# A change to a kernel

A Trainium2 kernel in raw Bass. Each change is traced through the code before it is run; then its result is given, and at the end why.

## The inputs

From the reference program:

~~~python
D_MODEL = 1024
BATCH = 1
SEQ = 256
DEPTH = 1
CHUNK = 64
Q_BLOCK = 128
A_HEADS = 8
A_HEAD_DIM = 64
A_WIDTH = A_HEADS * A_HEAD_DIM
IDX_HEADS = 8
IDX_DIM = 64
IDX_TOPK_MAX = 256
B_HEADS = 4
B_QK_DIM = 64
B_V_DIM = 128
B_QK_WIDTH = B_HEADS * B_QK_DIM
B_WIDTH = B_HEADS * B_V_DIM
MIX_WIDTH = A_WIDTH + B_WIDTH
IN_WIDTH = 3 * A_WIDTH + IDX_HEADS * IDX_DIM + IDX_DIM + IDX_HEADS + 2 * B_QK_WIDTH + 2 * B_WIDTH
REL_BUCKETS = 32
REL_MAX_DIST = 128
N_EXPERTS = 32
TOP_K = 4
D_FF = 1024
SWIGLU_LIMIT = 7.0
SWIGLU_ALPHA = 1.702
ROPE_BASE = 10000.0
RMS_EPS = 1e-5
LN_EPS = 1e-6
kernel_name = "hybrid_dsa_retention_moe_block"
_drawn_inputs = setup_inputs
def setup_inputs(seed: int = 0) -> dict:
    key = jax.random.key(seed)
    ks = jax.random.split(key, 16)
    f32 = jnp.float32
    def nrm(k, shape, scale):
        return jax.random.normal(k, shape, f32) * scale
    return {
        "x": nrm(ks[0], (BATCH, SEQ, D_MODEL), 1.0),
        "norm1_gain": 1.0 + nrm(ks[1], (DEPTH, D_MODEL), 0.02),
        "w_in": nrm(ks[2], (DEPTH, D_MODEL, IN_WIDTH), D_MODEL ** -0.5),
        "rel_bias": nrm(ks[3], (REL_BUCKETS, A_HEADS), 0.5),
        "idx_k_ln_gain": 1.0 + nrm(ks[4], (DEPTH, IDX_DIM), 0.02),
        "idx_k_ln_bias": nrm(ks[5], (DEPTH, IDX_DIM), 0.02),
        "ret_gn_gain": 1.0 + nrm(ks[6], (DEPTH, B_WIDTH), 0.02),
        "w_out": nrm(ks[7], (DEPTH, MIX_WIDTH, D_MODEL), MIX_WIDTH ** -0.5),
        "norm2_gain": 1.0 + nrm(ks[8], (DEPTH, D_MODEL), 0.02),
        "w_router": nrm(ks[9], (DEPTH, D_MODEL, N_EXPERTS), D_MODEL ** -0.5),
        "b_router": nrm(ks[10], (DEPTH, N_EXPERTS), 0.01),
        "w_mlp1": nrm(ks[11], (DEPTH, N_EXPERTS, D_MODEL, 2 * D_FF), D_MODEL ** -0.5),
        "b_mlp1": nrm(ks[12], (DEPTH, N_EXPERTS, 2 * D_FF), 0.01),
        "w_mlp2": nrm(ks[13], (DEPTH, N_EXPERTS, D_FF, D_MODEL), D_FF ** -0.5),
        "b_mlp2": nrm(ks[14], (DEPTH, N_EXPERTS, D_MODEL), 0.01),
        "final_gain": 1.0 + nrm(ks[15], (D_MODEL,), 0.02),
    }
def setup_inputs(seed=0):
    import zlib
    import numpy as np
    out = dict(_drawn_inputs(seed))
    spreads = {}
    factors = {'b_mlp1': 8.0, 'b_mlp2': 8.0, 'final_gain': 2.863}
    for name, (base, spread) in spreads.items():
        noise = np.random.default_rng([zlib.crc32(name.encode()), seed]).standard_normal(out[name].shape)
        drawn = base * np.exp(spread * noise) if base else spread * noise
        out[name] = jnp.asarray(drawn.astype(out[name].dtype))
    for name, factor in factors.items():
        out[name] = (out[name] * factor).astype(out[name].dtype)
    return out
~~~

## The kernel

This version passes the check below. Parts that the changes do not touch are left out, as marked.

~~~python
import numpy as np
import concourse.bass as bass
from concourse import mybir
from contextlib import ExitStack
F32 = mybir.dt.float32
BF16 = mybir.dt.bfloat16
I32 = mybir.dt.int32
ALU = mybir.AluOpType
ACT = mybir.ActivationFunctionType
AX = mybir.AxisListType
P = 128
D = 1024
S = 256
TT = S // P
KD = D // P
CH = 64
AH, DH = 8, 64
BH, BV = 4, 128
TOPK_KEYS = 64
NE, TOPK, FF = 32, 4, 1024
SLOTS = 64
# ... lines 22 to 28 left out
FAR = 1024.0
# ... lines 30 to 34 left out
def constants():
    ident = np.eye(P, dtype=np.float32)
# ... lines 37 to 46 left out
    before = (np.arange(P)[:, None] < np.arange(P)[None, :]).astype(np.float32)
    ones = np.ones((P, P), np.float32)
    slot = np.tile(np.arange(SLOTS, dtype=np.float32), (P, 1))
    pick = (np.arange(P)[:, None] % NE == np.arange(NE)[None, :]).astype(np.float32)
# ... lines 51 to 54 left out
def hybrid_block(nc, x, norm1_gain, w_in, rel_bias, idx_k_ln_gain, idx_k_ln_bias, ret_gn_gain, w_out,
# ... lines 56 to 58 left out
    with ctx:
        def sb(name, shape, dt=F32):
            return ctx.enter_context(nc.sbuf_tensor(name, shape, dt))
        def sem(name):
            return ctx.enter_context(nc.semaphore(name))
        w1r = sb("w1r", [P, 16, 2048])
        w2r = sb("w2r", [P, 4, 2048])
        acc = sb("acc", [P, TT, D])
        h2 = sb("h2", [P, TT, D])
        arena = sb("arena", [P, 5888])
        bias3 = sb("bias3", [96, 3072], BF16)
        small = sb("small", [P, 224])
        ident, slotn, pick = small[:, 0:128], small[:, 128:192], small[:, 192:224]
        sel_z = sb("sel_z", [96, 2, SLOTS], BF16)
# ... lines 73 to 80 stand in the diff
        one_ready = sem("one_ready"); zeros_ready = sem("zeros_ready")
        n_sweeps = sb("n_sweeps", [1, 1], I32)
        def carve(region, at, shape):
            n = int(np.prod(shape))
            v = region[:, at:at + n]
            if len(shape) == 2:
                v = v.rearrange("p (a b) -> p a b", a=shape[0])
            if len(shape) == 3:
                v = v.rearrange("p (a b c) -> p a b c", a=shape[0], b=shape[1])
            return v
        w2flat = w2r[:, :, :].rearrange("p a b -> p (a b)")
        low = w1r[:, 8:12, :].rearrange("p a b -> p (a b)")
        high = w1r[:, 12:16, :].rearrange("p a b -> p (a b)")
# ... lines 94 to 109 left out
        wout = carve(low, 0, [KD, D])
        qaT, kaT = carve(high, 0, [4, S]), carve(high, 1024, [4, S])
# ... lines 112 to 120 stand in the diff
        L = carve(arena, 2048, [AH, KW])
        bsrc = carve(arena, 2048, [3072])
        gain_rows, ln_rows = carve(arena, 1620, [P]), carve(arena, 1748, [P])
        kiT = carve(arena, 5120, [S])
        zeros = carve(arena, 5120, [S])
        kiw = carve(arena, 5376, [TT, 72])
        kin = carve(arena, 5520, [TT, P])
        x2T = carve(arena, 2048, [KD, S])
        lg, lw = carve(arena, 5120, [TT, 40]), carve(arena, 5200, [TT, 40])
# ... lines 130 to 136 stand in the diff
        hgT = carve(arena, 1280, [2, 4, P])
        glu, lin, sig = (carve(arena, 2304 + 512 * i, [512]) for i in range(3))
        ysb = carve(arena, 3840, [2, 512])
        gT = carve(arena, 4864, [2, S])
        actT = carve(arena, 5376, [4, P])
        fgb = w1r[:, 0, 0:1024]
# ... lines 143 to 149 stand in the diff
        bias_in = sem("bias_in"); bias_ready = sem("bias_ready"); bias_hi = sem("bias_hi"); bias_left = sem("bias_left"); bias_mid = sem("bias_mid"); pool_chain = sem("pool_chain")
        squared = sem("squared"); ms_ready = sem("ms_ready"); root_ready = sem("root_ready")
# ... lines 152 to 154 left out
        rank_first = sem("rank_first"); ranked = sem("ranked")
# ... lines 156 to 161 left out
        idx_mm = sem("idx_mm"); idx_relu = sem("idx_relu"); idx_added = sem("idx_added")
# ... lines 163 to 167 left out
        va_sb = sem("va_sb")
        log_mm = sem("log_mm"); log_sb = sem("log_sb"); nmax_ready = sem("nmax_ready")
        exp_done = sem("exp_done"); p_norm = sem("p_norm"); p_tr = sem("p_tr"); pT_act = sem("pT_act"); pT_dve = sem("pT_dve")
        pv_done = sem("pv_done"); mixA_sb = sem("mixA_sb")
        half_mm = sem("half_mm"); out_mm = sem("out_mm"); x2_ready = sem("x2_ready")
        h2_ready = sem("h2_ready"); x2_tr = sem("x2_tr"); x2T_act = sem("x2T_act"); x2T_dve = sem("x2T_dve"); wr_ready = sem("wr_ready"); route_mm = sem("route_mm")
        top_ready = sem("top_ready"); ex_done = sem("ex_done"); chosen_ready = sem("chosen_ready")
# ... lines 175 to 181 stand in the diff
        hg_sb = sem("hg_sb"); hg_tr = sem("hg_tr"); hgT_sb = sem("hgT_sb")
        z_read = sem("z_read"); glu_ready = sem("glu_ready");
# ... lines 184 to 192 left out
        w1_v = w_mlp1[0].rearrange("e (c p i a) f -> e c i p (a f)", c=2, p=P, i=2)
# ... lines 194 to 197 left out
        def _(sp):
            def load_win(c):
                if c >= 4:
                    sp.wait_ge(proj_done, c - 2)
                sp.dma_start(win[c % 4], win_v[:, :, CHUNK_COL[c]:CHUNK_COL[c] + 512]).then_inc(win_in[c % 4], 16)
            def load_w1(e, i, pair):
                sp.dma_start(w1r[:, 2 * pair:2 * pair + 2, :].rearrange("p a f -> p (a f)"), w1_v[e, i // 2, i % 2]).then_inc(w1_in[pair], 16)
            def load_w2(e, c):
                sp.dma_start(w2r[:, 2 * c:2 * c + 2, :].rearrange("p a f -> p (a f)"), w2_v[e, c]).then_inc(w2_in[c], 16)
            sp.dma_start(acc[:, 0, :], x_v[:, 0]).then_inc(x_in[0], 16)
            sp.dma_start(acc[:, 1, :], x_v[:, 1]).then_inc(x_in[1], 16)
            sp.dma_start(wki, win_v[:, :, 2048:2120]).then_inc(wki_in, 16)
            load_win(0)
            sp.dma_start(bsrc[0:32, 0:2048], b_mlp1[0]).then_inc(bias_in, 16)
            sp.dma_start(bsrc[0:32, 2048:3072], b_mlp2[0]).then_inc(bias_in, 16)
            load_win(1)
# ... lines 214 to 226 stand in the diff
            sp.wait_ge(L_ready, 4)
            sp.wait_ge(qkbT_tr, 2)
# ... lines 229 to 235 left out
            sp.dma_start(wout[:, 0:4], w_out[0].rearrange("(k p) n -> p k n", p=P)[:, 0:4]).then_inc(wout_in, 16)
            sp.wait_ge(log_mm, 4)
# ... lines 238 to 251 stand in the diff
                    load_w1(e, i, 4 * par + i)
            def next_w2(base, e):
# ... lines 254 to 284 left out
            sp.dma_start(fgb, final_gain.rearrange("(a d) -> a d", a=1).to_broadcast((P, D))).then_inc(fg_in, 16)
# ... lines 286 to 290 left out
        def _(pool):
            chain = [0]
            def link(ins):
                chain[0] += 1
                ins.then_inc(pool_chain, 1)
                pool.wait_ge(pool_chain, chain[0])
            for half in (slice(0, 64), slice(64, 128)):
                pool.dma_start(ln_rows[0:1, half], idx_k_ln_gain).then_inc(ln_in, 16)
# ... lines 299 to 304 stand in the diff
            raw = qkb.rearrange("p t (g n) -> p t g n", n=32)
            for dst, which in ((xcos, 0), (xsin, 1)):
                for tt in range(TT):
                    tab = rot[:, which, tt:tt + 1, :].to_broadcast((P, 16, 32))
# ... lines 309 to 313 left out
            nc.gpsimd.tensor_tensor(q4[:, :, 1, :], c4[:, :, 1, :], s4[:, :, 0, :], ALU.add).then_inc(rotated, 1)
            pool.wait_ge(relT_out, 16)
            pool.wait_ge(bias_ready, 1)
            t = rel_dram.tensor
            pool.dma_start(L[:, :, 0:P], bass.AP(t, S - 1, [[REL - 1, P], [P * REL, AH], [1, P]])).then_inc(relb_in, 16)
            pool.dma_start(L[:, :, P:KW], bass.AP(t, P - 1, [[REL - 1, P], [P * REL, AH], [1, S]])).then_inc(relb_in, 16)
# ... lines 320 to 326 left out
        def _(act):
# ... lines 328 to 330 left out
            act.dma_start(gain_rows[12:20, :], norm2_gain[0].rearrange("(k p) -> k p", p=P)).then_inc(gain_in, 16)
# ... lines 332 to 334 left out
            for t in range(TT):
# ... lines 336 to 338 left out
                nc.scalar.activation(square, acc[:, t, :], ACT.Square, accum_out=st[:, t:t + 1]).then_inc(squared, 1)
# ... lines 340 to 369 left out
            nc.scalar.activation(qbT, ps[:, 4, :].rearrange("p (h n) -> p h n", h=2), ACT.Copy).then_inc(qkbT_sb, 1)
            act.wait_ge(qkbT_tr, 2)
            nc.scalar.activation(kbT, ps[:, 5, :].rearrange("p (h n) -> p h n", h=2), ACT.Copy).then_inc(qkbT_sb, 1)
            act.wait_ge(row_mm, 1)
            nc.scalar.activation(rstd_row, ps[:, 6, 0:S], ACT.Copy).then_inc(row_sb, 1)
            act.wait_ge(bias_left, 1)
            nc.scalar.activation(bias3[32:64, :], bsrc[32:64, :], ACT.Copy).then_inc(bias_mid, 1)
            act.wait_ge(bias_left, 2)
            nc.scalar.activation(bias3[64:96, :], bsrc[64:96, :], ACT.Copy).then_inc(bias_ready, 1)
# ... lines 379 to 382 left out
            nc.scalar.activation(qaT[:, 2:4, :], ps[:, 3, :].rearrange("p (g n) -> p g n", g=2), ACT.Copy).then_inc(qa_act, 1)
# ... lines 384 to 391 left out
            def pT_out(h):
                act.wait_ge(p_tr, h + 1)
                if h >= 4:
                    act.wait_ge(pv_done, (h - 4) // 2 + 1)
                nc.scalar.activation(pT[:, h % 4, :], ps[:, 4 + h % 2, 0:KW], ACT.Copy).then_inc(pT_act, 1)
# ... lines 397 to 399 left out
            for t in range(TT):
                nc.scalar.activation(va[:, t, :], ps[:, 2 + t, :], ACT.Copy, scale=st[:, 6 + t:7 + t]).then_inc(va_sb, 1)
            for h in range(0, AH, 2):
                pT_out(h)
            nc.scalar.activation(spare[:, 0:1], spare[:, 1:2], ACT.Sqrt)
# ... lines 405 to 411 stand in the diff
                    act.wait_ge(squared, 2 + 2 * t + c)
                nc.scalar.activation(x2n[:, 0:512], acc[:, t, 512 * c:512 * c + 512], ACT.Square,
                                     accum_out=st[:, 100 + 2 * t + c:101 + 2 * t + c]).then_inc(squared, 1)
            def root2(t):
                act.wait_ge(first_half, t + 1)
# ... lines 417 to 441 stand in the diff
                    act.wait_ge(act_ready, base + e)
                nc.scalar.activation(sig, glu, ACT.Sigmoid, scale=1.702).then_inc(sig_ready, 1)
            def take_act(base, e):
                act.wait_ge(act_tr, base + e + 1)
                nc.scalar.activation(actT, ps[:, 7, :].rearrange("p (c n) -> p c n", c=4), ACT.Copy).then_inc(actT_sb, 1)
            def take_y(base, e, par):
# ... lines 448 to 451 left out
                nc.scalar.activation(ysb[hi:hi + 64, 1, :], ps[hi:hi + 64, 5, :], ACT.Copy).then_inc(y_sb, 1)
            def take_gT(half_base, m):
                act.wait_ge(gT_tr, half_base + m + 1)
                nc.scalar.activation(gT, ps[:, 6, :].rearrange("p (a n) -> p a n", a=2), ACT.Copy).then_inc(gT_sb, 1)
            def step(base, hb, m, par, first=False, last=False):
                e = 2 * m + par
# ... lines 458 to 464 stand in the diff
                    take_gT(hb, m)
                if last and par == 1:
# ... lines 467 to 474 stand in the diff
                    step(base, hb, m, 0)
                    step(base, hb, m, 1)
                m = NE // 2 - 1
                step(base, hb, m, 0)
# ... lines 479 to 485 stand in the diff
                with act.Fori(1, n) as r:
                    sweep(act.snap(r * NE), act.snap(r * (NE // 2)))
# ... lines 488 to 495 left out
        def _(dve):
            v = nc.vector
            chain = [0]
            def link(ins):
                chain[0] += 1
                ins.then_inc(dve_chain, 1)
                dve.wait_ge(dve_chain, chain[0])
# ... lines 503 to 506 left out
            v.tensor_copy(cols[:, 0:20], ps[:, 2, 384:404]).then_inc(cols_sb, 1)
            dve.wait_ge(cols_sb, 1)
            for g in range(4):
                t, k = g // 2, 4 * (g % 2)
                dve.wait_ge(xt_done, g + 1)
                v.tensor_tensor(hT[:, k:k + 4, P * t:P * t + P], ps[:, 4 + g, :].rearrange("p (k n) -> p k n", k=4),
                                cols[:, k:k + 4].rearrange("p (k a) -> p k a", a=1).to_broadcast((P, 4, P)),
                                ALU.mult).then_inc(hT_ready, 1)
# ... lines 515 to 528 left out
            v.tensor_scalar(st[:, 26:28], mv[:, :, 1], LN_EPS, None, ALU.add).then_inc(ms_ready, 1)
            dve.wait_ge(root_ready, 2)
            link(v.reciprocal(st[:, 30:32], st[:, 28:30]))
            for t in range(TT):
                v.tensor_scalar(kin[:, t, :].rearrange("p (a n) -> p a n", a=2),
                                kiw[:, t, 0:64].rearrange("p (a n) -> p a n", a=1).to_broadcast((P, 2, 64)),
                                mv[:, t, 0:1], st[:, 30 + t:31 + t], ALU.subtract, ALU.mult).then_inc(kin_ready, 1)
            for t in range(TT):
# ... lines 537 to 542 stand in the diff
            v.tensor_scalar(kiT, ps[:, 4, 0:S], cols[:, LNG:LNG + 1], cols[:, LNB:LNB + 1], ALU.mult, ALU.add).then_inc(kiT_sb, 1)
            for h in range(AH):
# ... lines 545 to 552 left out
                ins.then_inc(idx_added, 1)
                dve.wait_ge(idx_added, h + 1)
# ... lines 555 to 568 left out
            v.tensor_scalar(left[:, 0:P], left[:, 0:P], -3.2e38, MASKED, ALU.is_gt, ALU.mult).then_inc(mask_ready, 1)
            v.tensor_scalar(left[:, P:KW], left[:, P:KW], -3.2e38, MASKED, ALU.is_gt, ALU.mult).then_inc(mask_ready, 1)
            dve.wait_ge(bias_hi, 1)
# ... lines 572 to 580 stand in the diff
                link(v.reciprocal(gb[:, t, :], gb[:, t, :]))
                v.scalar_tensor_tensor(gb[:, t, :], ps[:, t, :], st[:, 6 + t:7 + t], gb[:, t, :], ALU.mult, ALU.mult).then_inc(g_silu, 1)
            dve.wait_ge(dec_in, 16)
            for h in range(BH):
                dve.wait_ge(ret_s, h // 2 + 1)
                v.tensor_tensor(sT[:, h, :], ps[:, 4 + h, 0:KW], dec[:, h, :], ALU.mult).then_inc(sT_sb, 1)
# ... lines 587 to 595 left out
            v.tensor_scalar(st[:, 80:88], gm[:, :, 1], LN_EPS, None, ALU.add).then_inc(ms_ready, 1)
            dve.wait_ge(root_ready, 3)
            link(v.reciprocal(st[:, 80:88], st[:, 88:96]))
            for t in range(TT):
# ... lines 600 to 604 left out
                v.tensor_tensor(yb[:, t, :], yb[:, t, :], gb[:, t, :], ALU.mult).then_inc(yb_ready, 1)
            dve.wait_ge(proj_done, 7)
            dve.wait_ge(row_sb, 1)
            for b in range(2):
                v.tensor_tensor(kaT[:, 2 * b:2 * b + 2, :], ps[:, b, :].rearrange("p (g n) -> p g n", g=2),
                                rstd_row.rearrange("p (a n) -> p a n", a=1).to_broadcast((P, 2, S)), ALU.mult).then_inc(ka_sb, 1)
            for b in range(2):
                dve.wait_ge(ob_tr, b + 1)
                v.tensor_tensor(mixT[:, 4 + 2 * b:6 + 2 * b, :], ps[:, 6 + b, :].rearrange("p (k n) -> p k n", k=2),
                                cols[:, GN + 2 * b:GN + 2 * b + 2].rearrange("p (k a) -> p k a", a=1).to_broadcast((P, 2, S)),
                                ALU.mult).then_inc(mixB_sb, 1)
            for h in range(AH):
# ... lines 617 to 619 left out
                v.scalar_tensor_tensor(L[:, h, P:KW], ps[:, 4 + h % 4, P:KW], st[:, 99:100], L[:, h, P:KW], ALU.mult, ALU.add).then_inc(log_sb, 1)
# ... lines 621 to 623 left out
                v.tensor_scalar(st[:, 16 + 2 * h:18 + 2 * h], st[:, 16 + 2 * h:18 + 2 * h], -1.0, None, ALU.mult).then_inc(nmax_ready, 1)
            for h in range(AH):
# ... lines 626 to 628 left out
                v.tensor_scalar(L[:, h, P:KW], L[:, h, P:KW], st[:, 49 + 2 * h:50 + 2 * h], None, ALU.mult).then_inc(p_norm, 1)
            def pT_out(h):
                dve.wait_ge(p_tr, h + 1)
# ... lines 632 to 640 left out
            def residual(t, c):
                dve.wait_ge(out_mm, 2 * t + c + 1)
                sl = acc[:, t, 512 * c:512 * c + 512]
                v.tensor_tensor(sl, ps[:, 2 * t + c, :], sl, ALU.add).then_inc(x2_ready, 1)
            def half2(t):
                dve.wait_ge(squared, 3 + 2 * t)
                v.tensor_scalar(st[:, 104 + t:105 + t], st[:, 100 + 2 * t:101 + 2 * t], 1.0 / D, RMS_EPS, ALU.mult, ALU.add).then_inc(first_half, 1)
# ... lines 648 to 665 stand in the diff
                v.tensor_scalar(chosen[:, t, :], lw[:, t, 0:NE], -3.2e38, None, ALU.is_lt).then_inc(chosen_ready, 1)
# ... lines 667 to 692 stand in the diff
            choose(1)
            place(1, rank_mm, 1)
            def gates():
                for t in range(TT):
                    dve.wait_ge(ex_done, t + 1)
                    link(v.reciprocal(st[:, 20 + t:21 + t], st[:, 10 + t:11 + t]))
# ... lines 699 to 719 stand in the diff
                for t in range(TT):
                    for which in range(2):
                        at = 64 * (par ^ which)
# ... lines 723 to 729 left out
            def swiglu(base, e, zb, free=True):
# ... lines 731 to 736 left out
                v.tensor_scalar(l3, z[:, :, :, 1], 7.0, -7.0, ALU.min, ALU.max).then_inc(z_read, 1)
                dve.wait_ge(z_read, base + e + 1)
                v.scalar_tensor_tensor(lin, lin, 1.0, glu, ALU.add, ALU.mult).then_inc(prod_ready, 1)
                dve.wait_ge(prod_ready, base + e + 1)
                dve.wait_ge(sig_ready, base + e + 1)
                v.tensor_tensor(lin, lin, sig, ALU.mult).then_inc(act_ready, 1)
# ... lines 743 to 749 left out
            def step(base, hb, m, par, first=False, last=False):
                e = 2 * m + par
                if not (last and par == 1):
                    one_hot(base, e + 1, 1 - par, free=not (first and par == 0))
                if not (first and par == 0):
# ... lines 755 to 760 stand in the diff
                    if par == 1:
                        gated_one_hot(base, hb, e + 1, m + 1, 0)
# ... lines 763 to 774 stand in the diff
                    step(base, hb, m, 1)
                m = NE // 2 - 1
                step(base, hb, m, 0)
                step(base, hb, m, 1, last=True)
                swiglu(base, NE - 1, 2)
                add_back(hb, NE // 2 - 1, 0)
                add_back(hb, NE // 2 - 1, 1, bank=0)
# ... lines 782 to 784 left out
            with dve.If(n > 1):
                with dve.Fori(1, n) as r:
                    v.tensor_scalar(rank[:, :, :], rank[:, :, :], -float(SLOTS), None, ALU.add).then_inc(shifted, 1)
# ... lines 788 to 791 left out
            for t in range(TT):
                dve.wait_ge(fin_sq, t + 1)
                v.tensor_scalar(st[:, 2 + t:3 + t], st[:, t:t + 1], 1.0 / D, RMS_EPS, ALU.mult, ALU.add).then_inc(fin_ms, 1)
                dve.wait_ge(fin_root, t + 1)
                link(v.reciprocal(st[:, 6 + t:7 + t], st[:, 4 + t:5 + t]))
                v.scalar_tensor_tensor(res[:, t, :], acc[:, t, :], st[:, 6 + t:7 + t], fgb, ALU.mult, ALU.mult).then_inc(res_ready, 1)
        @block.tensor
        def _(pe):
            mm = nc.tensor.matmul
# ... lines 801 to 872 left out
            for which in range(2):
                for g in range(2):
                    for t in range(TT):
                        at = 256 * which + 128 * g
# ... lines 877 to 883 stand in the diff
            pe.wait_ge(qkbT_sb, 2)
            pe.wait_ge(row_sb, 1)
# ... lines 886 to 925 left out
            for t in range(TT):
                for k in range(KD):
                    ins = mm(ps[:, 2 + t, :], hT[:, k, P * t:P * t + P], win[C_VA % 4][:, k, :], start=(k == 0), stop=(k == KD - 1))
                    if k % 4 == 1:
# ... lines 930 to 937 stand in the diff
            ins.then_inc(half_mm, 1)
            def values(g):
# ... lines 940 to 950 left out
            for g in range(4):
                for h in (2 * g, 2 * g + 1):
                    pe.wait_ge(p_norm, h + 1)
                    pe.wait_ge(log_sb, AH)
# ... lines 955 to 958 left out
                    ins.then_inc(p_tr, 1)
# ... lines 960 to 963 left out
            def project(t, c, ks=range(4)):
                for k in ks:
                    ins = mm(ps[:, 2 * t + c, :], mixT[:, k, P * t:P * t + P], wout[:, k, 512 * c:512 * c + 512], start=False, stop=(k == 3))
                if k == 3:
# ... lines 968 to 975 stand in the diff
                    if k == 0:
# ... lines 977 to 991 stand in the diff
            project(1, 0)
            x2_T(0, 1)
            project(1, 1, range(0, 2))
            pe.wait_ge(wr_ready, 1)
            route(0)
# ... lines 997 to 1012 stand in the diff
                                 h2[:, t, :].rearrange("p (j c q) -> p c j q", j=4, c=2)[:, c],
# ... lines 1014 to 1030 stand in the diff
                for n in range(2):
                    for c in range(2):
                        at = 1024 * c + 512 * n
# ... lines 1034 to 1036 left out
            def act_T(base, e):
                pe.wait_ge(act_ready, base + e + 1)
                pe.wait_ge(hgT_sb, base + hgT_until(e))
# ... lines 1040 to 1044 left out
            def down(base, e, par, free=True, tail=False):
# ... lines 1046 to 1048 left out
                for c in range(2):
                    at = 64 * (par ^ c)
                    mm(ps[at:at + 64, 4 + c, :], sel_y[:, par, :], bias3[:, 2048 + 512 * c:2560 + 512 * c], start=True, stop=False)
                for k in range(8):
                    if k % 4 == 0:
                        pe.wait_ge(w2_in[k // 4], 16 * base + 16 * (e + 1))
                    for c in range(2):
                        at = 64 * (par ^ c)
# ... lines 1057 to 1064 left out
            def scatter(base, hb, j, t, bank=4):
# ... lines 1066 to 1070 left out
                for c in range(2):
                    ins = mm(ps[:, bank + c, :], gT[:, c, P * t:P * t + P], ysb[:, c, :], start=True, stop=True)
# ... lines 1073 to 1079 stand in the diff
                ins.then_inc(gT_tr, 1)
            def step(base, hb, m, par, first=False, last=False):
                e = 2 * m + par
# ... lines 1083 to 1091 stand in the diff
                    if par == 0 and not first:
                        pe.wait_ge(gT_sb, hb + m)
                    gather(base, e + 1, 1 - par)
                z_rows(base, lap, 2, par)
                if par == 1 and not first:
                    scatter(base, hb, m - 1, 0)
                z_rows(base, lap, 3, par)
                if not tail:
                    gather_T(base, e + 1)
                z_rows(base, lap, 4, par)
                if par == 1 and not first:
                    scatter(base, hb, m - 1, 1)
                z_rows(base, lap, 5, par)
                if not head:
                    act_T(base, e - 1)
                z_rows(base, lap, 6, par)
                if par == 1:
                    gates_T(base, hb, m)
                z_rows(base, lap, 7, par)
                if not head:
                    if par == 1 and not first:
                        pe.wait_ge(added[1], hb + m)
                    down(base, e - 1, 1 - par, free=not (first and par == 1), tail=tail)
# ... lines 1115 to 1125 stand in the diff
                    step(base, hb, m, 0)
                    step(base, hb, m, 1)
                m = NE // 2 - 1
                step(base, hb, m, 0)
                step(base, hb, m, 1, last=True)
                down(base, NE - 1, 1)
                scatter(base, hb, NE // 2 - 1, 0)
                scatter(base, hb, NE // 2 - 1, 1, bank=0)
# ... lines 1134 to 1155 left out
~~~

## The check

Each version is built for the chip and then run in the instruction-level simulator with its race detector on. The run must end, and the outputs must be finite and agree with the reference within bounds. A version can fail by a data race, a semaphore race, a deadlock, NaN or inf, wrong values, a read of memory that it has not written, or a refusal by the build. The simulator fills memory that was never written with NaN and refuses most reads of bytes that still belong to an earlier tile.

## Change 1, to the kernel above

~~~diff
--- before.py
+++ after.py
@@ -73,8 +73,8 @@
         sel_y = sb("sel_y", [96, 2, SLOTS], BF16)
         rank = sb("rank", [P, TT, NE])
         gate = sb("gate", [P, TT, NE])
-        cols = sb("cols", [P, 22])
-        G1, GN, G2, LNG, LNB = 0, 8, 12, 20, 21
+        cols = sb("cols", [P, 30])
+        G1, GN, G2, LNG, LNB, GQ = 0, 8, 12, 20, 21, 22
         br = sb("br", [P, NE])
         st = sb("st", [P, 112])
         spare = sb("spare", [P, 3])
@@ -112,9 +112,6 @@
         rstd_row = carve(high, 2048, [S])
         pT = carve(high, 4096, [4, KW])
         va = carve(high, 5632, [TT, 512])
-        g2b = carve(high, 6656, [D])
-        before, ones = carve(high, 7680, [P]), carve(high, 7808, [P])
-        wr = carve(high, 7936, [KD, NE])
         mixT = carve(arena, 0, [KD, S])
         wki = carve(arena, 0, [KD, 72])
         relT, onehot, relb = carve(arena, 576, [REL]), carve(arena, 1088, [REL]), carve(arena, 1600, [AH])
@@ -130,7 +127,10 @@
         largest = carve(arena, 5432, [TT, 8])
         chosen, ex = carve(arena, 5280, [TT, NE]), carve(arena, 5344, [TT, NE])
         top8, top4 = carve(arena, 5408, [TT, 8]), carve(arena, 5424, [TT, TOPK])
-        x2n = carve(arena, 4096, [1024])
+        x2n = carve(arena, 4096, [512])
+        wr = carve(arena, 4608, [KD, NE])
+        before, ones = carve(arena, 5456, [P]), carve(arena, 5584, [P])
+        gain_q = carve(arena, 5760, [2, 4])
         onehotP = carve(arena, 0, [2, TT, SLOTS])
         gated = carve(arena, 256, [TT, 2, 128])
         hg = carve(arena, 768, [512])
@@ -143,7 +143,7 @@
         res = w1r[:, 1:2, :].rearrange("p a (t d) -> p (a t) d", t=TT)
         ps = ctx.enter_context(nc.psum_tensor("ps", [P, 8, 512], F32))
         x_in = [sem(f"x_in{t}") for t in range(TT)]; cols_sb = sem("cols_sb"); small_in = sem("small_in"); rel_in = sem("rel_in"); gain_in = sem("gain_in"); ln_in = sem("ln_in"); rot_in = sem("rot_in")
-        wki_in = sem("wki_in"); dec_in = sem("dec_in"); late_in = sem("late_in")
+        wki_in = sem("wki_in"); dec_in = sem("dec_in"); br_in = sem("br_in"); gq_in = sem("gq_in"); gq_sb = sem("gq_sb"); rank_in = sem("rank_in"); wr_in = sem("wr_in"); sel_first = sem("sel_first")
         win_in = [sem(f"win_in{i}") for i in range(4)]
         wout_in = sem("wout_in")
         relT_out = sem("relT_out"); relb_in = sem("relb_in")
@@ -175,7 +175,6 @@
         rank_mm = sem("rank_mm"); count_mm = sem("count_mm"); sweeps_ready = sem("sweeps_ready")
         dve_chain = sem("dve_chain")
         w1_in = [sem(f"w1_in{i}") for i in range(8)]
-        w1_first = sem("w1_first")
         w2_in = [sem(f"w2_in{i}") for i in range(2)]
         w1_used = sem("w1_used"); w2_used = sem("w2_used")
         p_ready = sem("p_ready"); gated_ready = sem("gated_ready"); gathered = sem("gathered")
@@ -214,13 +213,12 @@
             load_win(2)
             sp.dma_start(dec, c_dec.rearrange("p (h n) -> p h n", h=BH)).then_inc(dec_in, 16)
             load_win(3)
-            sp.dma_start(before, c_rank[:, 0:P]).then_inc(late_in, 16)
-            sp.dma_start(ones, c_rank[:, P:2 * P]).then_inc(late_in, 16)
-            sp.dma_start(wr, w_router[0].rearrange("(k p) e -> p k e", p=P)).then_inc(late_in, 16)
-            sp.dma_start(g2b, norm2_gain.to_broadcast((P, D))).then_inc(late_in, 16)
-            sp.dma_start(br[:, :], b_router.to_broadcast((P, NE))).then_inc(late_in, 16)
-            for c in range(4, 7):
-                load_win(c)
+            load_win(4)
+            sp.wait_ge(idx_added, AH)
+            sp.dma_start(before, c_rank[:, 0:P]).then_inc(rank_in, 16)
+            sp.dma_start(ones, c_rank[:, P:2 * P]).then_inc(rank_in, 16)
+            load_win(5)
+            load_win(6)
             for i, done in ((3, 5), (0, 6)):
                 sp.wait_ge(proj_done, done)
                 load_w1(0, i, i)
@@ -238,14 +236,14 @@
             load_w1(1, 2, 6)
             sp.wait_ge(proj_done, 8)
             load_w1(0, 2, 2)
+            sp.wait_ge(half_mm, 1)
+            load_w1(1, 1, 5)
+            sp.wait_ge(p_tr, AH)
+            sp.dma_start(wr, w_router[0].rearrange("(k p) e -> p k e", p=P)).then_inc(wr_in, 16)
             sp.wait_ge(pv_done, 4)
-            sp.dma_start(w1r[:, 14, :], w1_v[1, 1, 1, :, 0:2048]).then_inc(w1_first, 16)
+            load_w1(1, 3, 7)
             sp.wait_ge(out_mm, 4)
             load_w1(1, 0, 4)
-            load_w1(1, 1, 5)
-            sp.wait_ge(count_mm, 1)
-            sp.wait_ge(h2_ready, 4)
-            sp.dma_start(w1r[:, 15, :], w1_v[1, 1, 1, :, 2048:4096]).then_inc(w1_in[7], 16)
             def next_w1(base, e, par, pairs=range(4)):
                 for i in pairs:
                     sp.wait_ge(w1_used, 8 * base + (8 * (e - 2) + 2 * i + 2))
@@ -299,6 +297,8 @@
                 pool.dma_start(ln_rows[1:2, half], idx_k_ln_bias).then_inc(ln_in, 16)
             pool.dma_start(onehot[0:32, :], c_onehot).then_inc(rel_in, 16)
             pool.dma_start(relb[0:32, :], rel_bias).then_inc(rel_in, 16)
+            pool.dma_start(br[:, :], b_router.to_broadcast((P, NE))).then_inc(br_in, 16)
+            pool.dma_start(gain_q, norm2_gain[0].rearrange("(c q j) -> q c j", c=2, q=P)).then_inc(gq_in, 16)
             pool.dma_start(rot, c_rot.rearrange("p (a t n) -> p a t n", a=2, t=TT)).then_inc(rot_in, 16)
             pool.wait_ge(qkb_sb, 2)
             pool.wait_ge(rot_in, 16)
@@ -405,7 +405,7 @@
             def x2T_out(t):
                 act.wait_ge(x2_tr, 2 * t + 1)
                 nc.scalar.activation(x2T[:, 0:4, P * t:P * t + P],
-                                     ps[:, 4 + 2 * t, :].rearrange("p (k n) -> p k n", k=4), ACT.Copy).then_inc(x2T_act, 1)
+                                     ps[:, 4, :].rearrange("p (k n) -> p k n", k=4), ACT.Copy).then_inc(x2T_act, 1)
             def square_half(t, c):
                 act.wait_ge(x2_ready, 2 * t + c + 1)
                 if t or c:
@@ -417,25 +417,30 @@
                 act.wait_ge(squared, 4 + 2 * t)
                 nc.scalar.activation(st[:, 4 + t:5 + t], st[:, 101 + 2 * t:102 + 2 * t], ACT.Sqrt, scale=1.0 / D,
                                      bias=st[:, 104 + t:105 + t]).then_inc(root_ready, 1)
+            def copy_half(t, c):
+                nc.scalar.activation(h2[:, t, :].rearrange("p (j c q) -> p c j q", j=4, c=2)[:, c],
+                                     acc[:, t, 512 * c:512 * c + 512].rearrange("p (q j) -> p j q", j=4), ACT.Copy).then_inc(h2_ready, 1)
             square_half(0, 0)
             square_half(0, 1)
             root2(0)
             x2T_out(0)
+            copy_half(0, 0)
+            copy_half(0, 1)
             square_half(1, 0)
             x2T_out(1)
             square_half(1, 1)
             root2(1)
+            copy_half(1, 0)
+            copy_half(1, 1)
             for t in range(TT):
                 act.wait_ge(top_ready, t + 1)
                 nc.scalar.activation(top4[:, t, :], top8[:, t, 0:TOPK], ACT.Exp, bias=st[:, 8 + t:9 + t],
                                      accum_out=st[:, 10 + t:11 + t])
                 nc.scalar.activation(ex[:, t, :], lg[:, t, 0:NE], ACT.Exp, bias=st[:, 8 + t:9 + t]).then_inc(ex_done, 1)
             nc.scalar.activation(spare[:, 0:1], spare[:, 1:2], ACT.Sigmoid)
-            def take_hg(base, e, par):
-                act.wait_ge(gathered, base + e + 1)
+            def take_hg(base, e):
+                act.wait_ge(gathered, base + e)
                 nc.scalar.activation(hg, ps[:, 6, :], ACT.Copy).then_inc(hg_sb, 1)
-                act.wait_ge(hg_tr, base + e + 1)
-                nc.scalar.activation(hgT[:, par], ps[:, 7, :].rearrange("p (c n) -> p c n", c=4), ACT.Copy).then_inc(hgT_sb, 1)
             def sigmoid(base, e):
                 act.wait_ge(glu_ready, base + e + 1)
                 if not (isinstance(e, int) and e == 0 and isinstance(base, int)):
@@ -458,7 +463,7 @@
                 if not (first and par == 0):
                     sigmoid(base, e - 1)
                 if not (last and par == 1):
-                    take_hg(base, e + 1, 1 - par)
+                    take_hg(base, e + 1)
                 if not (first and par == 0):
                     take_act(base, e - 1)
                 if par == 1:
@@ -467,8 +472,9 @@
                     sigmoid(base, e)
                 if not (first and par == 0):
                     take_y(base, e - 1, 1 - par)
-            def sweep(base, hb):
-                take_hg(base, 0, 0)
+            def sweep(base, hb, start=False):
+                if not start:
+                    take_hg(base, 0)
                 step(base, hb, 0, 0, first=True)
                 step(base, hb, 0, 1, first=True)
                 with act.Fori(1, NE // 2 - 1) as m:
@@ -479,7 +485,7 @@
                 step(base, hb, m, 1, last=True)
                 take_act(base, NE - 1)
                 take_y(base, NE - 1, 1)
-            sweep(0, 0)
+            sweep(0, 0, start=True)
             act.wait_ge(sweeps_ready, 1)
             n = act.value_load(n_sweeps[0:1, 0:1], min_val=1, max_val=SWEEPS)
             with act.If(n > 1):
@@ -537,6 +543,8 @@
                 link(v.tensor_scalar(kiw[:, t, 64:72], kiw[:, t, 64:72], st[:, 6 + t:7 + t], IDX_SCALE, ALU.mult, ALU.mult))
             dve.wait_ge(relT_mm, 1)
             link(v.tensor_copy(cols[:, 20:22], ps[:, 5, 400:402]))
+            dve.wait_ge(gq_in, 16)
+            v.tensor_copy(cols[:, GQ:GQ + 8].rearrange("p (j c) -> p j c", j=4), gain_q.rearrange("p c j -> p j c")).then_inc(gq_sb, 1)
             dve.wait_ge(proj_done, 2)
             v.tensor_copy(qiT[:, 0:2, :], ps[:, 2, :].rearrange("p (g n) -> p g n", g=2)).then_inc(qi_dve, 1)
             dve.wait_ge(kiT_tr, 1)
@@ -572,9 +580,9 @@
             v.tensor_tensor(bsrc[32:64, :], bsrc[0:32, :], bias3[0:32, :], ALU.subtract).then_inc(bias_left, 1)
             dve.wait_ge(bias_mid, 1)
             v.tensor_tensor(bsrc[64:96, :], bsrc[32:64, :], bias3[32:64, :], ALU.subtract).then_inc(bias_left, 1)
-            dve.wait_ge(late_in, 80)
-            v.tensor_tensor(wr, wr, cols[:, G2:G2 + KD].rearrange("p (k a) -> p k a", a=1).to_broadcast((P, KD, NE)),
-                            ALU.mult).then_inc(wr_ready, 1)
+            for e in range(2):
+                ins = v.tensor_scalar(sel_z[:, e, :], pick[0:96, e:e + 1].to_broadcast((96, SLOTS)), 1.0, None, ALU.mult)
+            ins.then_inc(sel_first, 1)
             for t in range(TT):
                 dve.wait_ge(g_exp, t + 1)
                 link(v.tensor_scalar(gb[:, t, :], gb[:, t, :], 1.0, None, ALU.add))
@@ -648,18 +656,13 @@
             def norm2(t):
                 dve.wait_ge(root_ready, 4 + t)
                 v.reciprocal(st[:, 6 + t:7 + t], st[:, 4 + t:5 + t]).then_inc(norm2_ready, 1)
-            def scaled(t, c):
-                dve.wait_ge(x2_ready, 2 * t + c + 1)
-                v.tensor_tensor(h2[:, t, :].rearrange("p (j c q) -> p c j q", j=4, c=2)[:, c],
-                                acc[:, t, 512 * c:512 * c + 512].rearrange("p (q j) -> p j q", j=4),
-                                g2b[:, 512 * c:512 * c + 512].rearrange("p (q j) -> p j q", j=4), ALU.mult).then_inc(h2_ready, 1)
             def x2T_out(t):
                 dve.wait_ge(x2_tr, 2 * t + 2)
-                v.tensor_copy(x2T[:, 4:8, P * t:P * t + P], ps[:, 5 + 2 * t, :].rearrange("p (k n) -> p k n", k=4)).then_inc(x2T_dve, 1)
+                v.tensor_copy(x2T[:, 4:8, P * t:P * t + P], ps[:, 5, :].rearrange("p (k n) -> p k n", k=4)).then_inc(x2T_dve, 1)
             def choose(t):
                 dve.wait_ge(route_mm, t + 1)
                 dve.wait_ge(norm2_ready, t + 1)
-                link(v.scalar_tensor_tensor(lg[:, t, 0:NE], ps[:, t, 0:NE], st[:, 6 + t:7 + t], br[:, :], ALU.mult, ALU.add))
+                link(v.scalar_tensor_tensor(lg[:, t, 0:NE], ps[:, 6, NE * t:NE * t + NE], st[:, 6 + t:7 + t], br[:, :], ALU.mult, ALU.add))
                 link(v.max(top8[:, t, :], lg[:, t, 0:NE]))
                 link(v.tensor_copy(largest[:, t, 0:TOPK], top8[:, t, 0:TOPK]))
                 link(v.match_replace(lw[:, t, :], largest[:, t, :], lg[:, t, :], TAKEN))
@@ -667,26 +670,26 @@
                 v.tensor_scalar(st[:, 8 + t:9 + t], top8[:, t, 0:1], -1.0, None, ALU.mult).then_inc(top_ready, 1)
             def place(t, mm_done, count):
                 dve.wait_ge(mm_done, count)
-                link(v.scalar_tensor_tensor(rank[:, t, :], ps[:, 2, NE * t:NE * t + NE], FAR, chosen[:, t, :], ALU.add, ALU.mult))
+                link(v.scalar_tensor_tensor(rank[:, t, :], ps[:, 6, 64 + NE * t:64 + NE * t + NE], FAR, chosen[:, t, :], ALU.add, ALU.mult))
                 link(v.tensor_scalar(rank[:, t, :], rank[:, t, :], -FAR, None, ALU.add))
                 v.tensor_scalar(onehotP[:, 0, t, :], slotn, rank[:, t, 0:1], st[:, 6 + t:7 + t],
                                 ALU.is_equal, ALU.mult).then_inc(first_pick, 1)
+            dve.wait_ge(wr_in, 16)
+            v.tensor_tensor(wr, wr, cols[:, G2:G2 + KD].rearrange("p (k a) -> p k a", a=1).to_broadcast((P, KD, NE)),
+                            ALU.mult).then_inc(wr_ready, 1)
             dve.wait_ge(proj_done, 8)
+            dve.wait_ge(br_in, 16)
             residual(0, 0)
-            scaled(0, 0)
             residual(0, 1)
             half2(0)
-            scaled(0, 1)
             link(v.memset(lg[:, :, NE:40], TAKEN))
             link(v.memset(largest[:, :, TOPK:8], TAKEN))
             norm2(0)
             residual(1, 0)
             x2T_out(0)
-            scaled(1, 0)
             half2(1)
             choose(0)
             residual(1, 1)
-            scaled(1, 1)
             place(0, rank_first, 1)
             x2T_out(1)
             norm2(1)
@@ -699,21 +702,26 @@
                     link(v.scalar_tensor_tensor(gate[:, t, :], ex[:, t, :], st[:, 20 + t:21 + t], chosen[:, t, :], ALU.mult, ALU.mult))
             def count_sweeps():
                 dve.wait_ge(count_mm, 1)
-                link(v.tensor_reduce(st[0:1, 76:77], ps[0:1, 3, 0:NE], AX.X, ALU.max))
+                link(v.tensor_reduce(st[0:1, 76:77], ps[0:1, 5, 0:NE], AX.X, ALU.max))
                 for i in range(1, SWEEPS):
                     link(v.tensor_scalar(st[0:1, 76 + i:77 + i], st[0:1, 76:77], float(SLOTS * i), None, ALU.is_gt))
                 link(v.tensor_reduce(st[0:1, 80:81], st[0:1, 77:76 + SWEEPS], AX.X, ALU.add))
                 v.tensor_scalar(n_sweeps[0:1, 0:1], st[0:1, 80:81], 1.0, None, ALU.add).then_inc(sweeps_ready, 1)
             def one_hot(base, e, par, free=True):
                 if free:
-                    dve.wait_ge(gathered, base + e - 1)
+                    dve.wait_ge(hg_tr, base + e - 1)
                     dve.wait_ge(w1_used, 8 * base + 8 * (e - 1))
-                ins = v.tensor_scalar(sel_z[:, par, :], pick[0:96, bass.ds(e, 1)].to_broadcast((96, SLOTS)), 1.0, None, ALU.mult)
-                if not isinstance(e, int) or e > 0 or not isinstance(base, int):
-                    for t in range(TT):
-                        ins = v.tensor_scalar(onehotP[:, par, t, :], slotn, rank[:, t, bass.ds(e, 1)], st[:, 6 + t:7 + t],
-                                              ALU.is_equal, ALU.mult)
+                if not (isinstance(e, int) and e == 1 and isinstance(base, int)):
+                    v.tensor_scalar(sel_z[:, par, :], pick[0:96, bass.ds(e, 1)].to_broadcast((96, SLOTS)), 1.0, None, ALU.mult)
+                for t in range(TT):
+                    ins = v.tensor_scalar(onehotP[:, par, t, :], slotn, rank[:, t, bass.ds(e, 1)], st[:, 6 + t:7 + t],
+                                          ALU.is_equal, ALU.mult)
                 ins.then_inc(p_ready, 1)
+            def take_hgT(base, e, par):
+                dve.wait_ge(hg_tr, base + e + 1)
+                v.tensor_tensor(hgT[:, par].rearrange("p j (c n) -> p (j c) n", c=2), ps[:, 7, :].rearrange("p (b n) -> p b n", b=8),
+                                cols[:, GQ:GQ + 8].rearrange("p (b a) -> p b a", a=1).to_broadcast((P, 8, SLOTS)),
+                                ALU.mult).then_inc(hgT_sb, 1)
             def gated_one_hot(base, hb, e, m, par, free=True):
                 if par == 0 and free:
                     dve.wait_ge(gT_tr, hb + m)
@@ -755,6 +763,9 @@
                     swiglu(base, e - 1, 2 * (1 - par), free=not (first and par == 1))
                 if par == 1 and not first:
                     add_back(hb, m - 1, 0)
+                if not (last and par == 1):
+                    take_hgT(base, e + 1, 1 - par)
+                if par == 1 and not first:
                     add_back(hb, m - 1, 1)
                 pick_y(base, e, par, free=not first)
                 if not (last and par == 1):
@@ -763,12 +774,16 @@
                     else:
                         gated_one_hot(base, hb, e + 1, m, 1)
             def sweep(base, hb, start=False):
-                one_hot(base, 0, 0, free=False)
                 if start:
                     gates()
+                    dve.wait_ge(gq_sb, 1)
+                else:
+                    one_hot(base, 0, 0, free=False)
+                take_hgT(base, 0, 0)
+                step(base, hb, 0, 0, first=True)
+                if start:
                     count_sweeps()
                 gated_one_hot(base, hb, 0, 0, 0, free=False)
-                step(base, hb, 0, 0, first=True)
                 step(base, hb, 0, 1, first=True)
                 with dve.Fori(1, NE // 2 - 1) as m:
                     step(base, hb, m, 0)
@@ -877,7 +892,7 @@
                         ins = nc.tensor.transpose(ps[:, 4 + which, S * g + P * t:S * g + P * t + P], qkb[:, t, at:at + 128], ident)
                 ins.then_inc(qkbT_tr, 1)
             pe.wait_ge(diag_ready, 1)
-            pe.wait_ge(late_in, 80)
+            pe.wait_ge(rank_in, 32)
             mm(ps[:, 6, 0:S], ones, diag.rearrange("p t n -> p (t n)"), start=True, stop=True).then_inc(row_mm, 1)
             pe.wait_ge(qkb_sb, 2)
             chunk(C_GB, 0, by_token)
@@ -930,8 +945,9 @@
                         logits(2 * t + k // 4)
             ins.then_inc(proj_done, 1)
             pe.wait_ge(wout_in, 32)
-            pe.wait_ge(va_sb, 2)
-            for t in range(TT):
+            for t in range(TT):
+                if t == 1:
+                    pe.wait_ge(va_sb, 2)
                 for c in range(2):
                     for k in range(4, 8):
                         ins = mm(ps[:, 2 * t + c, :], mixT[:, k, P * t:P * t + P], wout[:, k, 512 * c:512 * c + 512], start=(k == 4), stop=False)
@@ -968,8 +984,10 @@
                     ins.then_inc(out_mm, 1)
             def x2_T(t, g):
                 pe.wait_ge(x2_ready, 2 * t + g + 1)
+                if t:
+                    pe.wait_ge((x2T_act, x2T_dve)[g], 1)
                 for k in range(4):
-                    ins = nc.tensor.transpose(ps[:, 4 + 2 * t + g, P * k:P * k + P], acc[:, t, P * (4 * g + k):P * (4 * g + k) + P], ident)
+                    ins = nc.tensor.transpose(ps[:, 4 + g, P * k:P * k + P], acc[:, t, P * (4 * g + k):P * (4 * g + k) + P], ident)
                 ins.then_inc(x2_tr, 1)
             def route(t):
                 for k in range(KD):
@@ -977,15 +995,22 @@
                         pe.wait_ge(x2T_act, t + 1)
                     if k == 4:
                         pe.wait_ge(x2T_dve, t + 1)
-                    ins = mm(ps[:, t, 0:NE], x2T[:, k, P * t:P * t + P], wr[:, k, :], start=(k == 0), stop=(k == KD - 1))
+                    ins = mm(ps[:, 6, NE * t:NE * t + NE], x2T[:, k, P * t:P * t + P], wr[:, k, :], start=(k == 0), stop=(k == KD - 1))
                 ins.then_inc(route_mm, 1)
-            def gather_first(t):
+            def gather_first(t, blocks):
                 pe.wait_ge(first_pick, t + 1)
                 pe.wait_ge(h2_ready, 2 * t + 2)
-                for c in range(2):
-                    ins = mm(ps[64 * c:64 * c + 64, 6, :], onehotP[:, 0, t, :],
-                             h2[:, t, :].rearrange("p (j c q) -> p c j q", j=4, c=2)[:, c], start=(t == 0), stop=(t == TT - 1))
+                for b in blocks:
+                    ins = mm(ps[:, 7, SLOTS * b:SLOTS * b + SLOTS], h2[:, t, P * b:P * b + P], onehotP[:, 0, t, :],
+                             start=(t == 0), stop=(t == TT - 1))
                 return ins
+            def z_bias(base, e, par, free=True):
+                if free:
+                    pe.wait_ge(z_read, base + e - 1)
+                for n in range(2):
+                    for c in range(2):
+                        at = 1024 * c + 512 * n
+                        mm(ps[64 * c:64 * c + 64, 2 * par + n, :], sel_z[:, par, :], bias3[:, at:at + 512], start=True, stop=False)
             project(0, 0)
             project(0, 1)
             x2_T(0, 0)
@@ -997,16 +1022,23 @@
             project(1, 1, range(2, 4))
             x2_T(1, 0)
             pe.wait_ge(chosen_ready, 1)
-            mm(ps[:, 2, 0:NE], before, chosen[:, 0, :], start=True, stop=True).then_inc(rank_first, 1)
+            mm(ps[:, 6, 64:64 + NE], before, chosen[:, 0, :], start=True, stop=True).then_inc(rank_first, 1)
             x2_T(1, 1)
             route(1)
-            gather_first(0)
-            mm(ps[:, 2, NE:2 * NE], ones, chosen[:, 0, :], start=True, stop=False)
+            pe.wait_ge(bias_ready, 1)
+            pe.wait_ge(sel_first, 1)
+            z_bias(0, 0, 0, free=False)
+            gather_first(0, range(0, 2))
+            mm(ps[:, 6, 64 + NE:64 + 2 * NE], ones, chosen[:, 0, :], start=True, stop=False)
             pe.wait_ge(chosen_ready, 2)
-            mm(ps[:, 2, NE:2 * NE], before, chosen[:, 1, :], start=False, stop=True).then_inc(rank_mm, 1)
-            gather_first(1).then_inc(gathered, 1)
+            mm(ps[:, 6, 64 + NE:64 + 2 * NE], before, chosen[:, 1, :], start=False, stop=True).then_inc(rank_mm, 1)
+            gather_first(0, range(2, 8))
+            gather_first(1, range(8)).then_inc(hg_tr, 1)
+            mm(ps[:, 5, 0:NE], ones, chosen[:, 0, :], start=True, stop=False)
+            mm(ps[:, 5, 0:NE], ones, chosen[:, 1, :], start=False, stop=True).then_inc(count_mm, 1)
+            z_bias(0, 1, 1, free=False)
             def gather(base, e, par):
-                pe.wait_ge(p_ready, base + e + 1)
+                pe.wait_ge(p_ready, base + e)
                 for t in range(TT):
                     for c in range(2):
                         ins = mm(ps[64 * c:64 * c + 64, 6, :], onehotP[:, par, t, :],
@@ -1014,17 +1046,10 @@
                                  start=(t == 0), stop=(t == TT - 1))
                 ins.then_inc(gathered, 1)
             def gather_T(base, e):
-                pe.wait_ge(hg_sb, base + e + 1)
+                pe.wait_ge(hg_sb, base + e)
                 for j in range(4):
                     ins = nc.tensor.transpose(ps[:, 7, P * j:P * j + P], hg[:, P * j:P * j + P], ident)
                 ins.then_inc(hg_tr, 1)
-            def z_bias(base, e, par, free=True):
-                if free:
-                    pe.wait_ge(z_read, base + e - 1)
-                for n in range(2):
-                    for c in range(2):
-                        at = 1024 * c + 512 * n
-                        mm(ps[64 * c:64 * c + 64, 2 * par + n, :], sel_z[:, par, :], bias3[:, at:at + 512], start=True, stop=False)
             def z_rows(base, lap, k, par):
                 if k % 2 == 0:
                     pe.wait_ge(w1_in[4 * par + k // 2], 16 * lap)
@@ -1073,7 +1098,7 @@
                 ins.then_inc(scattered, 1)
             def gates_T(base, hb, j):
                 pe.wait_ge(gated_ready, base + 2 * j + 2)
-                pe.wait_ge(hg_sb, base + (NE if isinstance(j, int) and j == NE // 2 - 1 else 2 * j + 3))
+                pe.wait_ge(hg_sb, base + (NE - 1 if isinstance(j, int) and j == NE // 2 - 1 else 2 * j + 2))
                 for which in range(2):
                     for t in range(TT):
                         ins = nc.tensor.transpose(ps[:, 6, S * which + P * t:S * which + P * t + P], gated[:, t, which, :], ident)
@@ -1083,9 +1108,8 @@
                 lap = hb + m + 1
                 head, tail = first and par == 0, last and par == 1
                 pe.wait_ge(hgT_sb, base + e + 1)
-                if first and par == 1:
-                    pe.wait_ge(w1_first, 16)
-                z_bias(base, e, par, free=not first)
+                if not (first and isinstance(base, int)):
+                    z_bias(base, e, par, free=not first)
                 z_rows(base, lap, 0, par)
                 z_rows(base, lap, 1, par)
                 if not tail:
@@ -1115,11 +1139,7 @@
             def sweep(base, hb, start=False):
                 if not start:
                     gather(base, 0, 0)
-                if start:
-                    pe.wait_ge(p_ready, 1)
-                    mm(ps[:, 3, 0:NE], ones, chosen[:, 0, :], start=True, stop=False)
-                    mm(ps[:, 3, 0:NE], ones, chosen[:, 1, :], start=False, stop=True).then_inc(count_mm, 1)
-                gather_T(base, 0)
+                    gather_T(base, 0)
                 step(base, hb, 0, 0, first=True)
                 step(base, hb, 0, 1, first=True)
                 with pe.Fori(1, NE // 2 - 1) as m:
~~~

### Trace

1. The hunks in order.
   - `cols` grows 22→30, with `GQ = 22`.
   - `g2b`, `before`, `ones` and `wr` leave `high`. `x2n` shrinks to 512. `wr` goes to arena 4608, `before` to 5456, `ones` to 5584, and `gain_q` is new at 5760.
   - `late_in` becomes `br_in`, `gq_in`, `gq_sb`, `rank_in`, `wr_in` and `sel_first`; `w1_first` goes.
   - SP loads `before`/`ones` after `idx_added`, `wr` after `p_tr`, and the w1 pairs 5, 7, 4 in one piece each.
   - Pool loads `br` and `gain_q`.
   - ACT copies plain x2 into `h2`. `take_hg` loses its hgT half and its counts drop by one.
   - DVE copies `gain_q` into `cols`, builds `sel_z` early, scales `wr` later, reads logits and ranks from bank 6 and counts from bank 5, and gains `take_hgT`.
   - PE: the `va_sb` wait moves to t = 1; x2 transposes use banks 4 and 5; `route` and rank matmuls use bank 6; `gather_first` writes bank 7 directly; `z_bias` is hoisted; counts shift by one.

2. `cols` costs 8 more floats per partition. The readers use `cols[:, GQ:GQ + 8]`, columns 22..29, inside 30. This closes.

3. Arena ranges. `L` is 2048..5120, `kiT` 5120..5376, `kiw` 5376 + 2·72 = 5520, `kin` 5520 + 2·128 = 5776. `wr` is 4608..4864, `before` 5456..5584, `ones` 5584..5712, `gain_q` 5760 + 8 = 5768. So `gain_q` lies inside `kin`: it is `kin[:, 1, 112:120]`. The question is who writes and reads those bytes, and in what order.

4. Writer one is Pool's `pool.dma_start(gain_q, norm2_gain[0]...).then_inc(gq_in, 16)`, issued before `rot` and with no printed wait between it and the loads before it. Writer two is DVE's `v.tensor_scalar(kin[:, t, :]..., ALU.subtract, ALU.mult).then_inc(kin_ready, 1)`; at t = 1 it covers 5648..5776. The only wait on `gq_in`, a name this change creates, is `dve.wait_ge(gq_in, 16)`, and it stands after both `kin` writes in DVE's program.

5. Could another wait order the two? `ln_in`, `rel_in`, `br_in` and `rot_in` belong to other DMAs. The Trainium skill's DMA page says that DMAs through one engine or queue are not ordered in their writes, and that only the full semaphore count shows a DMA's data landed. Only Pool waits for `rot_in`, and nothing passes that on to DVE before its `kin` writes. The DMA write and the DVE write are unordered: a data race in SBUF. PE also reads `kin` to form `kiT`, and nothing orders that read after the DMA either.

6. If the DMA lands first, `kin` overwrites it, and `v.tensor_copy(cols[:, GQ:GQ + 8]..., gain_q...)` copies normalised key values. If it lands between, `kin` is corrupt before PE's transpose. A good result needs a late landing that nothing enforces.

7. `before`/`ones` over `kiw` and `kin`: SP waits for `idx_added` ≥ AH, so the last weighting from `kiw` is complete and `kiT` was made long before. The row matmul waits for `rank_in` ≥ 32. `gain_q` ends at 5768, beyond `ones` at 5712. This closes.

8. `wr` over `L` heads 6 and 7: the load follows `sp.wait_ge(p_tr, AH)`, after the last transpose that reads `L`. DVE scales it after `wr_in`, and `route(0)` waits for `wr_ready`. `x2n` ends at 4608, where `wr` starts. `ysb` (3840..4864) overwrites `wr` only after expert 0's down projection, later in PE order than `route(1)`.

9. Bank 6. Logits take columns 0..63 and ranks 64..127. `place(0)` reads `ps[:, 6, 64 + NE * t:...]` after `rank_first`. PE continues with `x2_T(1, 1)`, which needs `x2_ready` 4; DVE issues `residual(1, 1)` immediately before `place(0)`. Then `route(1)` writes `ps[:, 6, 32:64]`; k = 0 needs `x2T_act` ≥ 2, which ACT gives after `x2_tr` 3. The DVE wait, `x2T_dve` ≥ 2, comes only at k = 4. Matmuls k = 0..3 are thus unordered with the DVE read in `place(0)`.

10. Do disjoint columns excuse it? The skill's PSUM page says a TensorE write and a VectorE read on one bank × quadrant collide even at disjoint columns. All 128 partitions are touched. Before the change the logits used bank t and the ranks bank 2. A second overlap: `choose(1)` reads columns 32..63 of bank 6 while PE's `ones` matmul into columns 96..127 waits, after `route(1)`, only for `bias_ready`, `sel_first`, `first_pick` 1 and `h2_ready`. These are possible bank conflicts.

11. Banks 4 and 5 for t = 1: `pe.wait_ge((x2T_act, x2T_dve)[g], 1)` orders the overwrite after the first reads. The count matmul into bank 5 follows `route(1)`'s wait for `x2T_dve` 2. This closes.

12. Hoisted `z_bias(0, 0, 0)` writes banks 0 and 1 after `x2_T(0, 1)` waited for both residual reads there. `z_bias(0, 1, 1)` writes 2 and 3 after `x2_ready` 4. `sel_first` and `bias_ready` precede both. This closes.

13. Counts. In sweep 0, `one_hot` runs for e = 1..31, giving `p_ready` 31; `gather(0, 1)` waits for 1, and in sweep 1 `one_hot(32, 0)` makes 32, matching `gather`'s base + 0. `hg_tr` starts at 1 from `gather_first`, so `take_hgT(0, 0)` waits for 1 and e = 31 for 32. `gathered` reaches 1 at e = 1, matching `take_hg`. `gates_T` at j = 0 needs `hg_sb` 2, and at j = 15 it needs 31. No deadlock appears.

14. w1 loads: pair 5 is `low` 4096..8191, `wout` k = 4..7, free after `half_mm`. Pair 7 is `high` 4096..8191, holding `pT` and `va`, free after `pv_done` 4. These close.

15. Ranking: the `gain_q`/`kin` overlap comes earliest and no schedule orders it, so the race detector should report two unordered writers of arena 5760..5768. Bank 6 adds a second race later. Wrong gains would follow if the run got past both. The forecast is a data race.

Verdict before the run: it fails with a data race (chance of passing: 3 in 100).

### Result

The version failed with a data race.

~~~text
RaceCondition: Single-core race (core 0)
WRITE(arena) without proper synchronization with prior op WRITE(arena) that updates gq_in to 16, but this WRITE only waited on gq_in >= 0. The prior op is SDMA packets on SWDGE queue 0 (qPoolDynamic) engines 0,1,2,3,4,5,6,7,8,9,10,11,12,13,14,15 (#7 on engine 0).
Prior Instruction I-596 :  PL DMACopy out=[dt.float32@arena_set+5760:[[5888, 128], [4, 2], [1, 4]]] in=[dt.float32@norm2_gain_set:[[4, 128], [512, 2], [1, 4]]] queue=qPoolDynamic mode=Copy oob_is_err=True cce_op=AluOpType.bypass single_packet=False ant_dge_precooked=False  update:S[gq_in]+=16
Current Instruction I-1047 : DVE TensorScalarPtr out=[dt.float32@arena_set+5648:[[5888, 128], [1, 128]]] in=[dt.float32@arena_set+5448:[[5888, 128], [0, 2], [1, 64]], dt.float32@st_set+34:[[112, 128], [1, 1]], dt.float32@st_set+31:[[112, 128], [1, 1]]] op0=AluOpType.subtract reverse0=False op1=AluOpType.mult reverse1=False apply_transpose=False is_tensor_scalar_addr=False is_scalar_tensor_tensor=False is_tensor_tensor_scan=False negate_second_output=False  update:S[kin_ready]++1
~~~

## Trying a fix

Steps 3 to 6 found this fault: I-596 is Pool's `gain_q` load at arena 5760, and I-1047 is DVE's `kin` write at t = 1, 5648..5776, which waited only on `gq_in` >= 0. Mended too: the bank 6 overlaps of steps 9 and 10, and the `gather_first` groups interleaved in bank 7.

~~~diff
--- before.py
+++ after.py
@@ -131,5 +131,5 @@
         wr = carve(arena, 4608, [KD, NE])
         before, ones = carve(arena, 5456, [P]), carve(arena, 5584, [P])
-        gain_q = carve(arena, 5760, [2, 4])
+        gain_q = carve(sb("gain_q", [P, 8]), 0, [2, 4])
         onehotP = carve(arena, 0, [2, TT, SLOTS])
         gated = carve(arena, 256, [TT, 2, 128])
@@ -998,10 +998,11 @@
                     ins = mm(ps[:, 6, NE * t:NE * t + NE], x2T[:, k, P * t:P * t + P], wr[:, k, :], start=(k == 0), stop=(k == KD - 1))
                 ins.then_inc(route_mm, 1)
-            def gather_first(t, blocks):
-                pe.wait_ge(first_pick, t + 1)
-                pe.wait_ge(h2_ready, 2 * t + 2)
-                for b in blocks:
-                    ins = mm(ps[:, 7, SLOTS * b:SLOTS * b + SLOTS], h2[:, t, P * b:P * b + P], onehotP[:, 0, t, :],
-                             start=(t == 0), stop=(t == TT - 1))
+            def gather_first():
+                pe.wait_ge(first_pick, TT)
+                pe.wait_ge(h2_ready, 2 * TT)
+                for b in range(8):
+                    for t in range(TT):
+                        ins = mm(ps[:, 7, SLOTS * b:SLOTS * b + SLOTS], h2[:, t, P * b:P * b + P], onehotP[:, 0, t, :],
+                                 start=(t == 0), stop=(t == TT - 1))
                 return ins
             def z_bias(base, e, par, free=True):
@@ -1025,14 +1026,13 @@
             mm(ps[:, 6, 64:64 + NE], before, chosen[:, 0, :], start=True, stop=True).then_inc(rank_first, 1)
             x2_T(1, 1)
+            pe.wait_ge(first_pick, 1)
             route(1)
             pe.wait_ge(bias_ready, 1)
             pe.wait_ge(sel_first, 1)
             z_bias(0, 0, 0, free=False)
-            gather_first(0, range(0, 2))
+            pe.wait_ge(chosen_ready, 2)
             mm(ps[:, 6, 64 + NE:64 + 2 * NE], ones, chosen[:, 0, :], start=True, stop=False)
-            pe.wait_ge(chosen_ready, 2)
             mm(ps[:, 6, 64 + NE:64 + 2 * NE], before, chosen[:, 1, :], start=False, stop=True).then_inc(rank_mm, 1)
-            gather_first(0, range(2, 8))
-            gather_first(1, range(8)).then_inc(hg_tr, 1)
+            gather_first().then_inc(hg_tr, 1)
             mm(ps[:, 5, 0:NE], ones, chosen[:, 0, :], start=True, stop=False)
             mm(ps[:, 5, 0:NE], ones, chosen[:, 1, :], start=False, stop=True).then_inc(count_mm, 1)
~~~

The load gets 32 bytes per partition of its own, so no `kin` write meets it. `route(1)` waits for `place(0)`, the `ones` matmul for `choose(1)`, and each bank 7 group closes before the next start clears written-bits. The new waits need only work already released, so no deadlock shows. The risks are the SBUF total, which printed tensors leave about 384 bytes under 208 KiB, and left-out carves under the other moved tiles. A pass is somewhat more likely than not. Chance of passing: 66 in 100.

The patched version passed the check.

The run confirms that the patched version passes; it was not run on a chip. `gain_q` in its own buffer cures the race without a new wait. The bank 6 and bank 7 hunks were not tested alone, so no run shows what either does by itself. `gather_first` adds more order than needed: its t = 0 matmuls now wait for both picks. Blocks 0 and 1 lose their place ahead of `rank_mm`, and the other t = 0 blocks no longer run before `place(1)` is done. A start at block 0 of t = 0 alone, with a stop at block 7 of t = 1 alone, would have kept the first order.

## Why change 1 failed

The deciding rule is on the Trainium skill's DMA page: only the full completion count shows that the data landed. Two writers of the same bytes therefore need an order or separate bytes. Where the DMA goes first, the later write must be ordered after the DMA is complete; where the DMA goes second, it must be issued only after the other write is complete. The first writer's data must also have been read before the second write replaces it, so here a wait on `gq_in` moved ahead of the `kin` writes would not be enough unless the copy into `cols` moved with it.

Before the change `gain_q` did not exist, and the norm2 gain row `g2b` lay in `high`, away from `kin`.

A chip is exposed too: the gains may be overwritten before `v.tensor_copy(cols[:, GQ:GQ + 8]...)`, or the DMA may damage `kin` before it is used. Whether either happens is not run.

The trace in hindsight. The forecast was right, for the real cause. Steps 3 to 5 decided it.

The result settles the `gain_q` doubt only. The bank 6 overlaps of steps 9 and 10 were not run by themselves; the patched version orders both, with a wait for `first_pick` before `route(1)` and a later `ones` matmul.

The trace missed a fault. `gather_first` had `start=(t == 0)` for all eight blocks of bank 7. By the skill's PSUM page each start clears the whole bank's bits, so at t = 1 blocks 0..6 would overwrite their t = 0 sums. The patched version finishes each block's pair of matmuls before the next start. No run showed that wrong result.

The remark in step 5 on PE's read of `kin` rests on left-out lines.

To carry over. When a change carves a new DMA target from a shared arena, add up its range against every live carve. Each overlapping compute access must either be ordered after that DMA's full count or be complete before the DMA is issued, and no write may replace data that is still to be read. When several accumulation groups are moved into one PSUM bank, also check which matmuls carry `start`.
